# GELU-gated multiply with hand-placed semaphores: granularity of the in-place compute step on the even buffers

A Trainium2 kernel in Tile, reviewed for correctness before it was run.

## The reference

~~~python
import numpy as np
from scipy.special import erf
def setup_inputs():
    batch, seq, dim = (32, 512, 2048)
    return {'x': np.random.randn(batch, seq, dim).astype(np.float32)}
def reference(x: np.ndarray) -> np.ndarray:
    half_dim = x.shape[-1] // 2
    x1, x2 = (x[..., :half_dim].copy(), x[..., half_dim:].copy())
    gelu_x1 = 0.5 * x1 * (1 + erf(x1 / np.sqrt(2)))
    return (gelu_x1 * x2).astype(np.float32)
import numpy as _np_drawn
_drawn = setup_inputs
def setup_inputs():
    _np_drawn.random.seed(182683824)
    return _drawn()
~~~

## The kernel before

This version failed with a data race:

~~~text
RaceCondition: Single-core race (core 0)
WRITE(x0_tile) without proper synchronization with prior op READ(x0_tile) which is DVE instruction #1, but this WRITE is only synchronized with DVE instructions through #0.
Prior Instruction I-89 : DVE TensorTensor wait:S[gelu_done]>=1 out=[dt.float32@x0_tile_set:[[16384, 128], [1, 4096]]] in=[dt.float32@x0_tile_set:[[16384, 128], [2048, 4], [1, 1024]], dt.float32@x0_tile_set+1024:[[16384, 128], [2048, 4], [1, 1024]]] op=AluOpType.mult  update:S[mul_done]++1
Current Instruction I-92 : DVE TensorTensor wait:S[gelu_done]>=2 out=[dt.float32@x0_tile_set+4096:[[16384, 128], [1, 4096]]] in=[dt.float32@x0_tile_set+8192:[[16384, 128], [2048, 4], [1, 1024]], dt.float32@x0_tile_set+9216:[[16384, 128], [2048, 4], [1, 1024]]] op=AluOpType.mult  update:S[mul_done]++1
~~~

~~~python
from contextlib import ExitStack
import concourse.bass as bass
import concourse.tile as tile
from concourse import bass_utils, mybir
from concourse._compat import with_exitstack
GELU = mybir.ActivationFunctionType.Gelu
@with_exitstack
def kernel_body(
    ctx: ExitStack,
    tc: tile.TileContext,
    x: bass.AP,
    out: bass.AP,
):
    nc = tc.nc
    P = nc.NUM_PARTITIONS
    x_flat = x.flatten_outer_dims()
    out_flat = out.flatten_outer_dims()
    n_rows, dim = x_flat.shape
    half = dim // 2
    R = 8
    B = 2 * R
    x_t = x_flat.rearrange("(n p r) d -> n p r d", p=P, r=B)
    o_t = out_flat.rearrange("(n p r) d -> n p r d", p=P, r=B)
    n_blocks = x_t.shape[0]
    bufs = [nc.alloc_sbuf_tensor(f"x{k}_tile", [P, B, half], x.dtype) for k in range(3)]
    odd = bufs[1]
    even_ready = [nc.alloc_semaphore(f"even_ready{k}") for k in range(2)]
    odd_ready = nc.alloc_semaphore("odd_ready")
    gelu_done = nc.alloc_semaphore("gelu_done")
    mul_done = nc.alloc_semaphore("mul_done")
    tail_stored = nc.alloc_semaphore("tail_stored")
    n = {sem.name: 0 for sem in [*even_ready, odd_ready, gelu_done, mul_done, tail_stored]}
    def counted(ins, sem, by):
        ins.then_inc(sem, by)
        n[sem.name] += by
    def even(i):
        return bufs[2 * (i % 2)]
    def load(buf, i, first_row, sem):
        ins = nc.sync.dma_start(
            out=buf[:].rearrange("p (r two) h -> p r (two h)", two=2),
            in_=x_t[i][:, first_row : first_row + R, :],
        )
        counted(ins, sem, 16)
        return ins
    def load_even(i):
        return load(even(i), i, 0, even_ready[i % 2])
    def load_odd(i):
        return load(odd, i, R, odd_ready)
    def store(queue, i, lo, hi, sem):
        queue.wait_ge(mul_done, n[mul_done.name])
        counted(queue.dma_start(out=o_t[i][:, lo:hi, :], in_=even(i)[:, lo:hi, :]), sem, 16)
    def compute(x_buf, gelu_buf, gelu_slots, out_buf, out_slots, lo, hi):
        counted(
            nc.scalar.activation(
                out=gelu_buf[:, gelu_slots, :], in_=x_buf[:, 2 * lo : 2 * hi : 2, :], func=GELU
            ),
            gelu_done,
            1,
        )
        nc.vector.wait_ge(gelu_done, n[gelu_done.name])
        counted(
            nc.vector.tensor_mul(
                out=out_buf[:, out_slots, :],
                in0=gelu_buf[:, gelu_slots, :],
                in1=x_buf[:, 2 * lo + 1 : 2 * hi : 2, :],
            ),
            mul_done,
            1,
        )
    for ins in (load_even(0), load_odd(0), load_even(1)):
        tc.no_tile_sem_insts.add(ins.ins.name)
    tc.close()
    tc.compile()
    for i in range(n_blocks):
        buf = even(i)
        last = i == n_blocks - 1
        ready = even_ready[i % 2]
        nc.scalar.wait_ge(ready, n[ready.name])
        for lo, hi in ((0, 4), (4, 8)):
            compute(buf, buf, slice(2 * lo, 2 * hi, 2), buf, slice(lo, hi), lo, hi)
        if last:
            store(nc.sync, i, 0, R, tail_stored)
        nc.scalar.wait_ge(mul_done, n[mul_done.name])
        nc.scalar.wait_ge(odd_ready, n[odd_ready.name])
        for lo, hi in ((0, 2), (2, 4), (4, 6), (6, 8)) if last else ((0, 4), (4, 8)):
            out_slots = slice(R + lo, R + hi)
            compute(odd, buf, out_slots, buf, out_slots, lo, hi)
            if last and hi % 4 == 0:
                store(nc.sync, i, R + hi - 4, R + hi, tail_stored)
        if not last:
            nc.sync.wait_ge(mul_done, n[mul_done.name])
            load_odd(i + 1)
            store(nc.scalar, i, 0, B, ready)
            if i + 2 < n_blocks:
                nc.sync.wait_ge(ready, n[ready.name])
                load_even(i + 2)
    nc.scalar.drain()
    for sem in (*even_ready, odd_ready):
        nc.scalar.sem_clear(sem)
    nc.vector.drain()
    nc.vector.sem_clear(gelu_done)
    nc.sync.sem_clear(mul_done)
    nc.sync.wait_ge(tail_stored, n[tail_stored.name]).then_inc(
        tail_stored, -n[tail_stored.name]
    )
_INS = ['x']
_OUTS = [((32, 512, 1024), 'float32')]
def kernel(**inputs):
    import numpy as _np
    import concourse.bacc as _bacc
    import concourse.tile as _tile
    from concourse import mybir as _mybir
    from concourse.bass_utils import run_bass_kernel_spmd as _run
    nc = _bacc.Bacc("TRN2", target_bir_lowering=False, num_devices=1)
    arrays, args = {}, []
    for name in _INS:
        a = _np.ascontiguousarray(inputs[name])
        if a.dtype.kind in "iu":
            a = a.astype(_np.int64)
        arrays[f"in_{name}_dram"] = a
        args.append(nc.dram_tensor(f"in_{name}_dram", a.shape, _mybir.dt.from_np(a.dtype), kind="ExternalInput").ap())
    for i, (shape, dtype) in enumerate(_OUTS):
        dt = _mybir.dt.from_np(_np.dtype(dtype))
        args.append(nc.dram_tensor(f"out_{i}_dram", shape, dt, kind="ExternalOutput").ap())
    with _tile.TileContext(nc) as tc:
        kernel_body(tc, *args)
    r = _run(nc, [arrays], core_ids=[0])
    got = tuple(r.results[0][f"out_{i}_dram"] for i in range(len(_OUTS)))
    return got[0]
~~~

## The change

The kernel computes gelu(x1) * x2 over 16384 rows in eight blocks of 128 partitions by 16 rows. It uses three 64 KiB-per-partition buffers and raw semaphores between the load queue, ScalarE, VectorE and the store queue. Rows 0 to 7 of a block sit interleaved in an even buffer and are compacted in place to its lower half, after which the products of the odd buffer fill the upper half and one large store writes all 16 rows. The change handles the eight even rows with one activation and one multiply instead of two of each, so the compaction is a single VectorE instruction.

~~~diff
--- before.py
+++ after.py
@@ -75,10 +75,9 @@
         buf = even(i)
         last = i == n_blocks - 1
         ready = even_ready[i % 2]
         nc.scalar.wait_ge(ready, n[ready.name])
-        for lo, hi in ((0, 4), (4, 8)):
-            compute(buf, buf, slice(2 * lo, 2 * hi, 2), buf, slice(lo, hi), lo, hi)
+        compute(buf, buf, slice(0, B, 2), buf, slice(0, R), 0, R)
         if last:
             store(nc.sync, i, 0, R, tail_stored)
         nc.scalar.wait_ge(mul_done, n[mul_done.name])
         nc.scalar.wait_ge(odd_ready, n[odd_ready.name])
~~~

## The check

The check is the build for the chip, then a run in the instruction-level simulator with its race detector on. The run must end, and the outputs must be finite and agree with the reference within bounds. The ways it can end:

A. it passes
B. a data race: two accesses to the same memory (SBUF, PSUM or DRAM) that nothing orders, a PSUM bank conflict among them
C. a semaphore race: a wait that different increments can meet, or an increment or clear that is not ordered with a wait and can change what the wait sees
D. deadlock or hang: instructions wait on each other for ever, whether the build finds the cycle, the simulator stops, or the run times out
E. NaN or inf turns up in an output or on the way
F. wrong values: finite, but they differ from the reference by more than the check allows
G. a read of memory that was never written or still holds another tile's data, or an access out of bounds
H. the build refuses the kernel: no space, an operand or instruction that the hardware rules do not allow, or a check of the builder such as low-precision accumulation
I. the chip stops the program with an error

## The review, before the run

**The reported race.** The old second multiply wrote slots 4..7, which the first had read, with no VectorE wait between them that covers the first: its wait is only on `gelu_done`. Now one instruction reads slots 0..15 and writes 0..7, so that pair is gone.

**Overlap inside the one multiply.** Output row r goes to slot r and reads slots 2r and 2r+1. For r≥1, slot r was consumed at row r//2, which is earlier. For r=0 it is the same element as `in0`. An fp32 `tensor_mul` has no two-port mode (the Trainium skill, "VectorE: DVE Perf Modes"), so one ascending stream is safe. The old I-89 had the same kind of overlap, and the detector reported only the later I-92.

**Upper half of the even buffer.** The even multiply reads slots 8..15, which ScalarE and then VectorE overwrite. ScalarE first executes `nc.scalar.wait_ge(mul_done, n[mul_done.name])`. VectorE's odd multiplies wait on `gelu_done` from activations issued after that wait. The chain even multiply, `mul_done`, ScalarE, `gelu_done`, odd multiply orders both writers. It also covers the even activation's writes to slots 8, 10, 12 and 14. The odd pieces are mutually disjoint.

**Odd buffer.** `load_odd(i + 1)` follows a sync wait for all multiplies so far: 3 per block, so 3(i+1). Each multiply waited for its activation, so both readers are finished. ScalarE waits for `odd_ready` at 16(i+1).

**Even buffers.** Each `ready` alternates load and store: 16, 32, 48, and so on. The store waits for `mul_done`. Sync waits for the store's total before `load_even(i + 2)`, and ScalarE waits for the load's total. No two increments of one `ready` are in flight together before a wait.

**Last block.** `mul_done` goes 21, 22, then 26. The sync store of slots 0..7 is disjoint from the writes to 8..15. The stores of 8..11 and 12..15 each follow their multiplies. `tail_stored` reaches 48, and the wait needs all three stores. All totals come from `counted`, so dropping an increment per block leaves no stale constant.

**Deadlock.** Sync's waits need only earlier ScalarE and VectorE work and sync's own earlier DMAs. The store that feeds its `ready` wait sits on ScalarE's queue behind a `mul_done` wait that can be met. No cycle found.

**Layout, space, numerics.** The load puts x1 of row r in slot 2r and x2 in slot 2r+1, so the strided slices match. Every slot is loaded before it is read. Three buffers take 192 KiB per partition, as before, which fits the usable space given in the Trainium skill, "SBUF — State Buffer". The larger operand is [128, 8, 1024] with three dimensions. All data is fp32, and Gelu is the erf-based function the reference wants.

**Clears.** `gelu_done` is cleared by VectorE, its only waiter, after the full count and a drain. `mul_done` is cleared by sync after waiting for 26, and ScalarE's last wait on it precedes the work that produced 26. `odd_ready` and `even_ready[1]` (112) were both fully awaited by ScalarE.

**Least trust: `even_ready[0]`.** It gets four loads and four stores, 128 in all. ScalarE's last wait is for 112, at block 6. Block 6's `store(nc.scalar, i, 0, B, ready)` adds the final 16. Because `i + 2 < n_blocks` is false there, nobody waits for it before `nc.scalar.sem_clear(sem)`. A drain idles the engine and is not shown to cover a DMA in flight.

No later wait uses this semaphore, and both the increment and the clear come after its last wait, so no wait can be met wrongly. The store and `load_odd(7)` start almost together at 8 MiB each. The clear comes only after that load and four more activations, so the store has probably landed. On a chip it should still be awaited: a late increment would leave the semaphore nonzero, and nothing guarantees the store has finished. A detector that pairs clears with increments would reject it. The old version stopped in block 0, so its run says nothing about this tail.

Chances: A 62%, B 6%, C 24%, D 2%, E 0.5%, F 2.5%, G 1%, H 1.5%, I 0.5%.

Forecast: A.

## The result

The version failed with a semaphore race.

~~~text
SemaphoreRace: Activation (I-235) clears semaphore 100:even_ready0 from 128 to 0 but is not ordered after these increments of it, which may then land after it:
  Activation (I-209) (incremented it to 128)
~~~

## The repair

A later version passed the same check. Against the failing version:

~~~diff
--- before.py
+++ after.py
@@ -89,7 +89,7 @@
         if not last:
             nc.sync.wait_ge(mul_done, n[mul_done.name])
             load_odd(i + 1)
-            store(nc.scalar, i, 0, B, ready)
+            store(nc.scalar, i, 0, B, ready if i + 2 < n_blocks else tail_stored)
             if i + 2 < n_blocks:
                 nc.sync.wait_ge(ready, n[ready.name])
                 load_even(i + 2)
~~~

## Why

**The fault.** The completion of one store is counted on a semaphore whose final value nothing waits for, and that semaphore is then cleared. The lines are `store(nc.scalar, i, 0, B, ready)` and, after the loop, `nc.scalar.sem_clear(sem)`.

**The arithmetic.** There are 16384 rows, and 128 × 16 rows to a block, so `n_blocks` is 8. Blocks 0, 2, 4 and 6 use `even_ready[0]`. Each gives it one load and one store of 16, so its total is 8 × 16 = 128.

ScalarE's waits on it are `nc.scalar.wait_ge(ready, n[ready.name])` at the top of those blocks. In block 6 the count is four loads plus three stores, which is 112. Block 6's store then raises the total to 128.

In blocks 0 to 5 the store is followed by `nc.sync.wait_ge(ready, n[ready.name])`, under `if i + 2 < n_blocks:`. In block 6 that test is 8 < 8, which is false. The last increment therefore has no waiter on any engine.

**The message.** It names Activation I-209 as the instruction that "incremented it to 128". By the count above this is block 6's store, which ScalarE issues. I-235 is the clear, also on Activation.

Both sit in one instruction stream, but a DMA increments its semaphore when its data lands, not when it is issued. `nc.scalar.drain()` stands between them, and the detector did not accept it as ordering the DMA's increment. So the increment to 128 may land after the clear.

`even_ready[1]` escapes. It gets four loads and three stores, 112 in all, because block 7 is the last and stores to `tail_stored`. ScalarE waits for that full 112 in block 7. `odd_ready` is likewise awaited in full.

**The change itself.** Merging the even rows into one `compute` did not create this fault. The tail has the same lines in the earlier version, whose reported race was between the first two multiplies of block 0. The merge removed that pair, and the later version, which keeps the merge, passes.

**The repair.** The one changed line is `store(nc.scalar, i, 0, B, ready if i + 2 < n_blocks else tail_stored)`. Only block 6 takes the new branch.

`even_ready[0]` now ends at 112, which ScalarE has already awaited in block 6 before it clears the semaphore. `tail_stored` rises from 48 to 64: block 6's store plus the last block's three. `nc.sync.wait_ge(tail_stored, n[tail_stored.name])` uses the counted total, so it now waits for block 6's store too. Four stores from two queues share this semaphore, but its only wait asks for the full total, so a partial count cannot satisfy it.

This is a cure and not a silencing. The unordered increment is gone from the cleared semaphore, and the kernel now waits for a store that it had not waited for. The compute lines have nothing to do with it.

**Not settled.** No run shows whether the increment would in practice have landed after the clear, or whether the failing version's output was right. A wait on ScalarE for 128 before the clear should also order the two (not run).

## On a chip

It could do harm if block 6's store were late: the increment would leave `even_ready0` nonzero after the clear, so a later launch that finds the semaphore so could pass its first wait early, and nothing in the kernel makes its end wait for that output. This rests on the code and on the Trainium skill, "DMA: Bandwidth & Descriptors", which has the increment follow the landed data and wants a DMA semaphore to be 0 at first use. How likely the late landing is, nothing shown tells.

## The review in hindsight

The review named the cause exactly, with the right numbers (128 in all, last wait 112, the false `i + 2 < n_blocks`), and even wrote that a "detector that pairs clears with increments would reject it". It still chose A, with C at 24%.

The step that misled the forecast is "No later wait uses this semaphore, and both the increment and the clear come after its last wait, so no wait can be met wrongly." Within one launch that is true, but the forecast rested on it as if the detector cared only about waits, although the review itself allowed for one that pairs clears with increments. A clear is itself an update that must be ordered after the increments it erases, or the semaphore may not end at zero.

The next argument, "so the store has probably landed", is about timing and gives no ordering. The load and the activations it leans on come after waits on `even_ready[1]`, `odd_ready` and `mul_done`, none of which block 6's store increments.

The code pointed to C. Every other semaphore is awaited to its full total before it is reset, and `tail_stored` exists to wait for the last block's stores. A total of 128 against a highest wait of 112 was the one exception. The review's remark that the old run said nothing about the tail was correct, and it meant the tail had not yet been tested.

## What to carry to other kernels

For each semaphore that is cleared, compare its final total with the highest value that the clearing engine, or an engine ordered before the clear, has waited for; a gap points to an increment that must be shown to be ordered before the clear in some other way. Look first at the last trips of a pipelined loop, where a guard such as `i + 2 < n_blocks` can drop the wait but keep the DMA. Neither issuing the DMA and the clear from one engine nor a drain between them made the detector treat the completion as ordered. When a repair removes the first reported race, check the code beyond it afresh, since the earlier report may say nothing about it.
